# A change to a kernel

A Trainium2 kernel in raw Bass. Each change is traced through the code before it is run; then its result is given, and at the end why.

## The inputs

From the reference program:

~~~python
D_MODEL = 2048
BATCH = 1
SEQ = 512
DEPTH = 1
DEC_BATCH = 8
DEC_SEQ = 8
PAST_LEN = 4096
PAGE_SIZE = 128
A_HEAD = 64
A_WIDTH = D_MODEL // 2
A_HEADS = A_WIDTH // A_HEAD
A_DECAY_LORA = 64
A_ICL_LORA = 64
A_GATE_LORA = 160
A_GN_EPS = 64e-5
B_HEADS = 8
B_QK_HEAD = (D_MODEL // 2) // B_HEADS
B_V_HEAD = 2 * B_QK_HEAD
B_QK_WIDTH = B_HEADS * B_QK_HEAD
B_V_WIDTH = B_HEADS * B_V_HEAD
RET_CHUNK = 128
ROT_BASE = 10000.0
N_KEYS = 128
N_EXPERTS = N_KEYS * N_KEYS
PEER_HEADS = 8
PEER_QDIM = 256
PEER_TOPK = 16
PEER_BLOCK = 128
NORM_EPS = 1e-6
SHIFT_W = 3 * A_WIDTH + A_DECAY_LORA + A_ICL_LORA + A_GATE_LORA
A_SPLITS = [A_WIDTH, 2 * A_WIDTH, 3 * A_WIDTH, 3 * A_WIDTH + A_DECAY_LORA,
            3 * A_WIDTH + A_DECAY_LORA + A_ICL_LORA]
IN_SPLITS = [SHIFT_W, SHIFT_W + B_QK_WIDTH, SHIFT_W + 2 * B_QK_WIDTH,
             SHIFT_W + 2 * B_QK_WIDTH + B_V_WIDTH, SHIFT_W + 2 * B_QK_WIDTH + 2 * B_V_WIDTH]
IN_W = IN_SPLITS[-1] + 2 * D_MODEL
def setup_inputs(seed: int = 0) -> dict:
    key = jax.random.key(seed)
    ks = jax.random.split(key, 32)
    def nrm(k, shape, scale):
        return jax.random.normal(k, shape, F32) * scale
    L = DEPTH
    return {
        'x_prompt': nrm(ks[0], (BATCH, SEQ, D_MODEL), 1.0),
        'x_sample': nrm(ks[1], (DEC_BATCH, DEC_SEQ, D_MODEL), 1.0),
        'state_shift': nrm(ks[2], (L, DEC_BATCH, SHIFT_W), 1.0),
        'state_wkv': nrm(ks[3], (L, DEC_BATCH, A_HEADS, A_HEAD, A_HEAD), 0.3),
        'state_ret': nrm(ks[4], (L, DEC_BATCH, B_HEADS, B_QK_HEAD, B_V_HEAD), 0.3),
        'norm1': 1.0 + nrm(ks[5], (L, D_MODEL), 0.02),
        'w_in': nrm(ks[6], (L, D_MODEL, IN_W), D_MODEL ** -0.5),
        'mu_shift': jax.random.uniform(ks[7], (L, SHIFT_W), F32),
        'w0': jax.random.uniform(ks[8], (L, A_WIDTH), F32, -4.0, 1.0),
        'w_w2': nrm(ks[9], (L, A_DECAY_LORA, A_WIDTH), 0.1 * A_DECAY_LORA ** -0.5),
        'a0': nrm(ks[10], (L, A_WIDTH), 0.1),
        'w_a2': nrm(ks[11], (L, A_ICL_LORA, A_WIDTH), 0.1 * A_ICL_LORA ** -0.5),
        'w_g2': nrm(ks[12], (L, A_GATE_LORA, A_WIDTH), A_GATE_LORA ** -0.5),
        'k_k': 0.85 + nrm(ks[13], (L, A_WIDTH), 0.05),
        'k_a': 1.0 + nrm(ks[14], (L, A_WIDTH), 0.05),
        'r_k': nrm(ks[15], (L, A_WIDTH), 0.1),
        'lnx_w': 1.0 + nrm(ks[16], (L, A_WIDTH), 0.02),
        'lnx_b': nrm(ks[17], (L, A_WIDTH), 0.02),
        'w_pa': nrm(ks[18], (L, A_WIDTH, D_MODEL), A_WIDTH ** -0.5),
        'w_pb': nrm(ks[19], (L, B_V_WIDTH, D_MODEL), B_V_WIDTH ** -0.5),
        'w_out': nrm(ks[20], (L, D_MODEL, D_MODEL), D_MODEL ** -0.5),
        'norm2': 1.0 + nrm(ks[21], (L, D_MODEL), 0.02),
        'peer_wq': nrm(ks[22], (L, D_MODEL, PEER_HEADS * PEER_QDIM), D_MODEL ** -0.5),
        'peer_keys': nrm(ks[23], (L, PEER_HEADS, 2, N_KEYS, PEER_QDIM // 2), (PEER_QDIM // 2) ** -0.5),
        'peer_u': nrm(ks[24], (L, N_EXPERTS, D_MODEL), D_MODEL ** -0.5),
        'peer_v': nrm(ks[25], (L, N_EXPERTS, D_MODEL), PEER_HEADS ** -0.5),
        'norm_f': 1.0 + nrm(ks[26], (D_MODEL,), 0.02),
    }
def setup_inputs(seed=0):
    import zlib
    import numpy as np
    out = dict(_drawn_inputs(seed))
    spreads = {}
    factors = {'w_w2': 6.602, 'lnx_w': 10.471, 'lnx_b': 10.995, 'norm_f': 24.264, 'norm2': 9.109}
    for name, (base, spread) in spreads.items():
        noise = np.random.default_rng([zlib.crc32(name.encode()), seed]).standard_normal(out[name].shape)
        drawn = base * np.exp(spread * noise) if base else spread * noise
        out[name] = jnp.asarray(drawn.astype(out[name].dtype))
    for name, factor in factors.items():
        out[name] = (out[name] * factor).astype(out[name].dtype)
    return out
~~~

## The kernel

This version passes the check below. Parts that the changes do not touch are left out, as marked.

~~~python
from contextlib import ExitStack
import numpy as np
import concourse.bass as bass
from concourse import mybir
F32 = mybir.dt.float32
F32R = mybir.dt.float32r
U32 = mybir.dt.uint32
ALU = mybir.AluOpType
ACT = mybir.ActivationFunctionType
AX = mybir.AxisListType
P = 128
D = 2048
DC = D // P
TP = 512
NSEQ, LSEQ = 8, 8
TS = NSEQ * LSEQ
T = TP + TS
# ... lines 18 to 24 left out
PH = 8
NK = 128
TOPK = 16
NTT = -(-T // P)
# ... lines 29 to 32 left out
RC = 128
NRC = TP // RC
# ... lines 35 to 40 left out
class Steps:
    def __init__(self, sem, names):
        self.sem, self.names, self.n = sem, {x: k + 1 for k, x in enumerate(names)}, len(names)
        self.told = 0
    def ahead(self, eng):
# ... lines 46 to 56 left out
        self.tiles = [("l", n) for n in range(3)] + [(x, 0) for x in "rkv"]
# ... lines 58 to 74 left out
def project3(pe, out, wh, wl, ah, al, k=DC):
# ... lines 76 to 85 left out
    return nc.alloc_sbuf_tensor_at(name, shape, dt, offset=nc.sbuf_base - 4 * int(np.prod(shape[1:])))
def low(dve, out, whole, high):
    return dve.tensor_tensor(out, whole, high.bitcast(F32), ALU.subtract)
def norm_stage(nc, K, tag, src, dst, gain, load=None, store=None, parts=None):
    if parts:
        K.normed_by = src, gain
        return
    with ExitStack() as ctx:
        ld = [ctx.enter_context(nc.semaphore(tag + f"_loaded{q}")) for q in range(4)] if load is not None else []
        sq = ctx.enter_context(nc.semaphore(tag + "_squared"))
        ss = ctx.enter_context(nc.semaphore(tag + "_summed"))
        ms = ctx.enter_context(nc.semaphore(tag + "_mean"))
        rs = ctx.enter_context(nc.semaphore(tag + "_rstd"))
        dn = ctx.enter_context(nc.semaphore(tag + "_normed"))
        st = ctx.enter_context(nc.semaphore(tag + "_stored")) if store is not None else None
# ... lines 101 to 104 left out
        def _(sp):
            if load is not None:
                for q in range(4):
                    sp.dma_start(src[:, 4 * q:4 * q + 4, :], load[:, 4 * q:4 * q + 4, :]).then_inc(ld[q], 16)
# ... lines 109 to 139 left out
def inverse_plan():
    return [
# ... lines 142 to 145 left out
        ("D1", "G", "IF", "L", None, None),
        ("f8", "H", "E", None, "A", None),
        ("D2", "J", "A", "B", None, None),
        ("D", "L", "B", "G", None, None),
# ... lines 150 to 153 left out
        ("h", "L", "G", "B", None, None),
        ("Z", "J", "B", "Z", None, None),
    ]
def rwkv_stage(nc, K, a):
    with ExitStack() as ctx:
        def sb(name, shape):
            return ctx.enter_context(nc.sbuf_tensor("rwkv_" + name, shape, F32))
        def sem(name):
            return ctx.enter_context(nc.semaphore("rwkv_" + name))
# ... lines 163 to 169 stand in the diff
        par = sb("par", [P, PAIRS, 10])
        lmu = sb("lmu", [P, 3])
# ... lines 172 to 179 left out
        gbuf = sb("gbuf", [P, T])
        zx = sb("zx", [P, 3, 1 + TP + NSEQ * (LSEQ + 1)])
# ... lines 182 to 188 stand in the diff
        xm = sb("xm", [P, NCH, 4, C])
        edge = sb("edge", [P, NCH, 2, C])
# ... lines 191 to 194 left out
        big = um = cs[:, 0:NSEQ * HEAD].rearrange("p (b v) -> p b v", b=NSEQ)
        vm = cse[:, 0:NSEQ * HEAD].rearrange("p (b v) -> p b v", b=NSEQ)
        r1, y1 = kk[:, 0:HEAD], kk[:, HEAD:2 * HEAD]
# ... lines 198 to 200 left out
        ROWS2 = [slice(HEAD * h, HEAD * h + HEAD) for h in range(2)]
# ... lines 202 to 204 left out
        mats = {x: by_chunk(y) for x, y in zip("ABEGHJL", (rs, ks, kk, at, sg, cs, cse))}
        def part(x, c):
            return x[:, C * c:C * c + C]
# ... lines 208 to 220 left out
        v_s = Steps(sem("vector"), ["sh_r", "sh_k", "ksq", "sh_v", "cse", "max", "rp", "b", "pq", "bv"]
# ... lines 222 to 227 left out
        p_s = Steps(sem("pool"), ["kp"])
        made, copied, gate_out = sem("tile_made"), sem("tile_copied"), sem("gate_stored")
# ... lines 230 to 235 stand in the diff
        after.update({x: 1 for x in chain if x[0] in "RU"})
        points = ["w", "a", "g", "ss", "bon", "x"] + [x[0] for x in plan] + chain + ["sY", "sU", "sV", "sS"]
# ... lines 238 to 242 left out
        assert total == DC * per, total
        assert ends["bon"] == [0] and ends["U5"] + ends["R5"] == [1] and ends["sS"] == [2]
        consts = sem("consts")
        w_in, split_h, split_l = sem("tile_in"), sem("tile_high"), [sem("tile_low0"), sem("tile_low1")]
# ... lines 247 to 257 left out
        W, A = K.ps[:, 4:6, 0:HT], K.ps[:, 6:8, 0:HT]
# ... lines 259 to 261 left out
        def evacuate(act, z, src, n=P):
# ... lines 263 to 285 left out
        CONSTS = 16 * (7 + 2 * 6)
        block = ctx.enter_context(nc.Block())
# ... lines 288 to 302 stand in the diff
                        sp.dma_start(raw[:, :, :], src).then_inc(w_in, 16)
            load(0)
# ... lines 305 to 307 left out
            for h, r in enumerate(ROWS2):
                own = slice(C * h, C * h + C)
# ... lines 310 to 316 left out
            for n in range(1, 4):
                load(n)
# ... lines 319 to 338 left out
        def _(pool):
# ... lines 340 to 370 left out
            for i in range(PAIRS):
                pool.wait_ge(v_s.sem, v_s.of(i, "rp"))
                pool.wait_ge(a_s.sem, a_s.of(i, "exp"))
                pool.tensor_tensor(kf[:, :], kf[:, :], cs[:, :], ALU.mult).then_inc(p_s.step("kp"), 1)
# ... lines 375 to 377 left out
        @block.scalar
        def _(act):
# ... lines 380 to 387 stand in the diff
                    act.wait_ge(w_in, 16 * n + 16)
                    act.copy(wh[:, n % 2, :, 0:m], raw[:, :, 0:m]).then_inc(split_h, 1)
            def copy_out(n):
                x, j = tiles[n]
# ... lines 392 to 399 left out
                elif x == "g":
                    act.wait_ge(gate_out, 16 * j)
                    act.copy(halves(gbuf[:, :]), Z[n % 2]).then_inc(copied, 1)
# ... lines 403 to 416 left out
            for c in range(DC):
                act.copy(K.hn_high[:, c, :], K.hn[:, c, :]).then_inc(hn_h, 1)
# ... lines 419 to 431 left out
            for i in range(PAIRS):
# ... lines 433 to 436 left out
                act.copy(halves(gg[:, :]), W).then_inc(a_s.step("gg"), 1)
# ... lines 438 to 444 left out
                act.activation(cs[:, :], cs[:, :], ACT.Exp, scale=DECAY).then_inc(a_s.step("exp"), 1)
# ... lines 446 to 451 left out
                for j, (n, g) in enumerate(products):
                    name, _, _, to, _, _ = plan[n]
                    s = slice(GRP * g, GRP * g + GRP)
                    if to and name not in by_vector:
                        act.wait_ge(pe_s.sem, pe_s.of(i, label(n, g)))
                        src = X[j % 4][:, 0:GRP * C].rearrange("p (a b) -> p a b", a=GRP)
                        act.copy(zz[:, s, :] if to == "Z" else mats[to][:, s, :], src).then_inc(a_s.step(label(n, g)), 1)
# ... lines 459 to 461 left out
                for c in range(NCH - 1):
                    act.wait_ge(pe_s.sem, pe_s.of(i, f"Y{c}"))
                    act.copy(yy[:, c, :], X[2][:, 0:HEAD]).then_inc(a_s.step(f"Y{c}"), 1)
# ... lines 465 to 481 left out
        def _(pe):
            pe_s.ahead(pe)
            def project_pieces(lo, hi):
                for q in range(lo, hi):
# ... lines 486 to 489 left out
                    if c == 0:
                        pe.wait_ge(split_l[n % 2], n // 2 + 1)
# ... lines 492 to 521 left out
            for i in range(PAIRS):
# ... lines 523 to 545 left out
                for c in range(NCH):
# ... lines 547 to 557 left out
                    both(y[:, 2 * C:3 * C], part(vs, c), eye[:, :]).then_inc(pe_s.step(f"x{c}"), 1)
# ... lines 559 to 633 left out
                both(X[0], b, cs[:, 0:NSEQ * HEAD], stop=False)
                both(X[0], k, cse[:, 0:NSEQ * HEAD], start=False).then_inc(pe_s.step("sS"), 1)
# ... lines 636 to 641 left out
                    decay_rows(i + 1)
        @block.vector
# ... lines 644 to 651 stand in the diff
                    k = slice(4 * quarters[0], 4 * quarters[-1] + 4)
                    last = low(dve, wl[:, n % 2, k, 0:m], raw[:, k, 0:m], wh[:, n % 2, k, 0:m])
                    if 3 in quarters:
                        last.then_inc(split_l[n % 2], 1)
            lows(0)
            for c in range(DC):
                dve.wait_ge(hn_h, c + 1)
                low(dve, K.low[:, c, :], K.hn[:, c, :], K.hn_high[:, c, :]).then_inc(hn_l, 1)
            lows(1)
            dve.wait_ge(consts, CONSTS)
            for t, (n, out) in enumerate(((P, lo0), (P, lo1), (32, lo2))):
                lows(t + 2)
# ... lines 664 to 669 left out
            for i in range(PAIRS):
# ... lines 671 to 681 left out
                dve.tensor_tensor(ksq[:, :], kk[:, :], kk[:, :], ALU.mult).then_inc(v_s.step("ksq"), 1)
# ... lines 683 to 691 left out
                dve.tensor_tensor(cse[:, :], cs[:, :], sg[:, :], ALU.subtract).then_inc(v_s.step("cse"), 1)
# ... lines 693 to 710 left out
                dve.tensor_tensor(bb[:, :], kk[:, :], at[:, :], ALU.mult).then_inc(v_s.step("b"), 1)
# ... lines 712 to 719 left out
                dve.tensor_tensor(halves(ksq[:, :]), W, halves(vs[:, :]), ALU.mult).then_inc(v_s.step("bv"), 1)
# ... lines 721 to 821 left out
                dve.tensor_tensor(kk[:, :], kk[:, :], ksq[:, :], ALU.add)
                dve.drain()
                dve.tensor_tensor(oo[:, :], kk[:, :], gg[:, :], ALU.mult).then_inc(v_s.step("oa"), 1)
                dve.drain()
def ret_stage(nc, K, a):
    K.x1_at = nc.sbuf_base - 4 * DC * T
    K.hn_at = K.low.manual_sbuf_range[0]
    assert K.hn_high_at == K.x1_at
    K.high = K.hn_high
    with ExitStack() as ctx:
        def sb(name, shape, dt=F32):
            return ctx.enter_context(nc.sbuf_tensor("ret_" + name, shape, dt))
        def sem(name):
            return ctx.enter_context(nc.semaphore("ret_" + name))
# ... lines 836 to 851 stand in the diff
        ot, o2, gate, ob = (sb(x, [P, 2, T]) for x in ("ot", "o2", "gate", "ob"))
        rstd, gbuf = sb("rstd", [P, T]), sb("gbuf", [P, T])
# ... lines 854 to 859 left out
        tiles = [(x, 0) for x in TILES[:4]]
        for i in range(HB - 1):
# ... lines 862 to 867 stand in the diff
        for c in range(NRC):
            fill_of.update({f"o{c}": 3, f"R{c}": 4})
        fill_of[f"o{NRC}"] = 4
# ... lines 871 to 878 left out
        assert total == len(TILES) * DC
        def ended(i, x):
            return [4 + len(TILES) * i + t for t in ends[x]]
        pe_s = Steps(sem("tensor"), ["swq", "swk", "t0", "t1", "t2"]
                     + [f"s{c}" for c in range(NT)] + [x for c in range(NRC) for x in (f"o{c}", f"R{c}")]
                     + [f"o{NRC}"] + [f"RS{p}" for p in range(4)] + ["ss"])
        v_s = Steps(sem("vector"), ["q", "k"] + [f"s{c}" for c in range(NT)]
                    + [f"R{c}" for c in range(NRC)] + [f"RS{p}" for p in range(4)] + ["ms", "ob"])
        a_s = Steps(sem("scalar"), ["vt0", "vt1", "vt2"] + [f"o{c}" for c in range(NT)] + ["sq", "rstd"])
        w_in = [sem("w_in0"), sem("w_in1")]
        made, split_h, split_l, copied = sem("tile_made"), sem("weights_high"), sem("weights_low"), sem("tile_copied")
# ... lines 890 to 894 left out
        def chunk(c):
            return slice(RC * c, RC * c + (RC if c < NRC else TS))
        block = ctx.enter_context(nc.Block())
# ... lines 898 to 911 stand in the diff
                    if i >= 2:
                        sp.wait_ge(v_s.sem, v_s.of(i - 2, "ms"))
                    sp.dma_start(con[:, i % 2, :], a["c_ret"][i]).then_inc(cons[i % 2], 16)
            def state_in(i):
# ... lines 916 to 922 stand in the diff
            head_in(0)
            state_in(0)
            for n in range(2, 6):
                load(n)
            for i in range(HB):
                for t in range(len(TILES)):
                    n = 4 + len(TILES) * i + t
                    load(n + 2)
# ... lines 931 to 933 left out
                            state_in(i)
                    if tiles[n][0] == "G":
# ... lines 936 to 941 stand in the diff
            def pieces(lo, hi):
# ... lines 943 to 950 stand in the diff
                        t = slice(h * HT, (h + 1) * HT)
                        pe.matmul(z[:, h, :], w, K.high[:, c, t], start=(c == 0), stop=False)
                        pe.matmul(z[:, h, :], w, K.low[:, c, t], start=False, stop=False)
                    for h in range(2):
                        t = slice(h * HT, (h + 1) * HT)
                        last = pe.matmul(z[:, h, :], v, K.high[:, c, t], start=False, stop=(c == DC - 1))
# ... lines 957 to 960 left out
            def head(i):
# ... lines 962 to 993 left out
                for c in range(NRC):
                    pe.wait_ge(v_s.sem, v_s.of(i, f"R{c - 1}" if c else f"s{NRC}"))
# ... lines 996 to 1007 left out
                pe.wait_ge(a_s.sem, a_s.of(i, f"o{NRC - 1}"))
# ... lines 1009 to 1016 left out
                last.then_inc(pe_s.step(f"o{NRC}"), 1)
                fill(f"o{NRC}")
                for p in range(4):
                    pe.wait_ge(v_s.sem, v_s.of(i, f"R{NRC - 1}" if p < 3 else "RS0"))
                    for b in (2 * p, 2 * p + 1):
                        last = pe.matmul(X[1 + p % 3][:, VH * (b % 2):VH * (b % 2) + VH], kds[:, b, :],
                                         vt[0:TS, NRC, :], start=True, stop=True)
# ... lines 1024 to 1035 left out
        @block.scalar
        def _(act):
# ... lines 1038 to 1047 stand in the diff
                act.wait_ge(made, n + 1)
                z = Z[n % 2]
                if x == "q":
                    act.wait_ge(v_s.sem, v_s.of(j, "q", 1))
                    last = act.copy(halves(qr[:, :]), z)
                elif x == "k":
                    act.wait_ge(v_s.sem, v_s.of(j, "k", 1))
                    last = act.activation(halves(kr[:, :]), z, ACT.Copy, scale=float(P) ** -0.5)
                elif x in ("v0", "v1"):
                    act.wait_ge(pe_s.sem, pe_s.of(j, "t2", 1))
                    last = act.copy(halves(vf[:, int(x[1]), :]), z)
                elif x in ("g0", "g1"):
                    act.wait_ge(v_s.sem, v_s.of(j, "ob", 1))
                    last = act.activation(halves(gate[:, int(x[1]), :]), z, ACT.Silu)
                else:
# ... lines 1063 to 1069 stand in the diff
                part(n + 2)
            def head(i):
                def finished(x):
                    for n in ended(i, x):
                        part(n + 2)
                        tile_out(n)
                for k, x in enumerate(points):
                    if k:
                        finished(points[k - 1])
                    if x == "t2":
                        for b in range(2):
                            act.wait_ge(pe_s.sem, pe_s.of(i, f"t{b}"))
                            act.copy(vt[:, 2 * b:2 * b + 2, :], X[b].rearrange("p (c v) -> p c v", c=2))\
                                .then_inc(a_s.step(f"vt{b}"), 1)
                        act.wait_ge(pe_s.sem, pe_s.of(i, "t2"))
                        act.copy(vt[0:TS, NRC, :], X[2][0:TS, 0:VH]).then_inc(a_s.step("vt2"), 1)
                    elif x in [f"o{c}" for c in range(NT)]:
# ... lines 1087 to 1091 left out
                        if c == NRC:
# ... lines 1093 to 1101 left out
                act.dma_start(a["ret_out"][i, :, 0, :], rst[:, NRC % 2, :]).then_inc(stored, 16)
# ... lines 1103 to 1105 left out
            act.wait_ge(stored, 48 * HB + 48)
        @block.vector
# ... lines 1108 to 1117 stand in the diff
            def head(i):
                own = head_constants(i)
                def finished(x):
                    for n in ended(i, x):
                        part(n + 2)
# ... lines 1123 to 1189 left out
    K.gb_raw = K.gate_raw[DC:2 * DC]
    K.merged_into = m
def merge_b_stage(nc, K, a, m, m_low, oh, m_high):
    assert K.merged_into is m
    K.m_low, K.ob_high = m_low, oh
def out_stage(nc, K, a, m_high, m_low, x1):
    m, bh = K.merged_into, K.ob_high
    with ExitStack() as ctx:
        def sb(name, shape, dt=F32):
            return ctx.enter_context(nc.sbuf_tensor("mo_" + name, shape, dt))
        def sem(name):
            return ctx.enter_context(nc.semaphore("mo_" + name))
        todo = list(range(K.gates_made, 2 * DC))
        units = [("g", g) for g in todo] + [(x, j) for x in "abo" for j in range(DC)]
# ... lines 1204 to 1223 stand in the diff
        copied, stored = sem("gate_copied"), sem("gate_stored")
        opened, merged, m_h, m_l = sem("gate_opened"), sem("merged"), sem("m_high"), sem("m_low")
        added = sem("added")
        squared, summed, saved = sem("squared"), sem("squares_summed"), sem("x1_saved")
        block = ctx.enter_context(nc.Block())
# ... lines 1229 to 1233 left out
        def _(sp):
            def load(u):
                x, j = units[u]
                if x == "g":
# ... lines 1238 to 1245 stand in the diff
                    sp.wait_ge(merged, n - 1)
                if n in todo:
                    sp.wait_ge(stored, 16 * todo.index(n) + 16)
                sp.dma_start(side[:, n % 2, :], K.gate_raw[n]).then_inc(side_in[n % 2], 16)
# ... lines 1250 to 1260 stand in the diff
            for u, (x, j) in enumerate(units):
                if u + 2 < len(units):
                    load(u + 2)
# ... lines 1264 to 1271 left out
                if u == first["a"]:
                    sp.wait_ge(made, u)
                    for q in range(4):
                        sp.dma_start(ob[:, 4 * q:4 * q + 4, :].rearrange("p (i h) t -> p i h t", h=2),
                                     K.ob[2 * q:2 * q + 2].rearrange("i p h t -> p i h t")).then_inc(quarter_in[q], 16)
                if u == first["o"]:
                    sp.wait_ge(made, u)
                    for q in range(4):
                        sp.dma_start(x1[:, 4 * q:4 * q + 4, :], a["x"][:, 4 * q:4 * q + 4, :]).then_inc(quarter_in[q], 16)
# ... lines 1281 to 1286 left out
        def _(pe):
            for u, (x, j) in enumerate(units):
                bh_, bl_ = {"g": (K.high, K.low), "a": (oh, ol), "b": (bh, bl), "o": (mh, m_low)}[x]
                if u:
                    pe.wait_ge(split_l, u)
                if (x, j) == ("a", 0):
                    pe.wait_ge(oa_low, 1)
                if u >= 4:
                    y, k = units[u - 4]
                    if y == "g":
                        pe.wait_ge(copied, u - 3)
                    elif y == "o":
                        pe.wait_ge(added, k + 1)
                    else:
# ... lines 1301 to 1308 stand in the diff
                        pe.wait_ge(m_l, c + 1)
                    for h in range(2):
                        t = slice(h * HT, (h + 1) * HT)
                        pe.matmul(z[:, h, :], wh[:, c, :], bh_[:, c, t], start=(c == 0), stop=False)
                        pe.matmul(z[:, h, :], wh[:, c, :], bl_[:, c, t], start=False, stop=False)
                    for h in range(2):
                        t = slice(h * HT, (h + 1) * HT)
                        last = pe.matmul(z[:, h, :], wl[:, c, :], bh_[:, c, t], start=False, stop=(c == deep[x] - 1))
                last.then_inc(made, 1)
        @block.scalar
        def _(act):
            def part(u):
# ... lines 1321 to 1331 stand in the diff
            for u, (x, j) in enumerate(units):
                if x in "ab":
                    n = turn(x, j)
                    act.wait_ge(side_in[n % 2], 16 * (n // 2) + 16)
                    act.activation(side[:, n % 2, :], side[:, n % 2, :], ACT.Sigmoid).then_inc(opened, 1)
# ... lines 1337 to 1343 stand in the diff
                    if u >= 2:
                        act.wait_ge(stored, 16 * (u - 1))
                    act.copy(halves(spare[:, u % 2, :]), Z[u % 4]).then_inc(copied, 1)
                if x == "b":
                    act.wait_ge(merged, turn(x, j) + 1)
                    act.copy(mh[:, j, :], m[:, j, :]).then_inc(m_h, 1)
# ... lines 1350 to 1357 left out
        def _(dve):
            def part(u):
                x, _ = units[u]
                k = deep[x]
# ... lines 1362 to 1371 stand in the diff
            for u, (x, j) in enumerate(units):
                if x in "ab":
# ... lines 1374 to 1379 left out
                    else:
                        dve.tensor_tensor(own, own, Z[u % 4], ALU.mult)
                        dve.drain()
# ... lines 1383 to 1389 stand in the diff
                    part(u + 2)
                for c in ob_chunks(x, j):
                    dve.wait_ge(ob_high, c + 1)
                    low(dve, bl[:, c, :], ob[:, c, :], bh[:, c, :]).then_inc(ob_low, 1)
                if x == "b":
                    dve.wait_ge(m_h, j + 1)
                    low(dve, m_low[:, j, :], m[:, j, :], mh[:, j, :]).then_inc(m_l, 1)
# ... lines 1397 to 1401 left out
    K.top = top_v, top_i
def pick_stage(nc, K, a, top_v, top_i, slots):
    assert K.top == (top_v, top_i)
def gates_stage(nc, K, a, slots):
# ... lines 1406 to 1415 left out
    with ExitStack() as ctx:
        def sem(name):
            return ctx.enter_context(nc.semaphore("ah_" + name))
        def sb(name, shape, dt=F32):
            return ctx.enter_context(nc.sbuf_tensor("ah_" + name, shape, dt))
# ... lines 1421 to 1428 left out
        wh, base = over("wh", [P, 2, DC, P], base, F32R)
        wl, keys_at = over("wl", [P, 2, DC, P], base, F32R)
# ... lines 1431 to 1471 left out
        K.h = nc.dram_tensor("h_kept", (ROWS, P, T), F32, kind="Internal").ap()
# ... lines 1473 to 1494 left out
        def raw(p, n):
# ... lines 1496 to 1515 left out
        def _(sp):
# ... lines 1517 to 1542 left out
            def part(p, n):
                sp.dma_start(raw(p, n), a["peer_u"][PLAIN + 2 * p + n // 2, :, KH * (n % 2):KH * (n % 2) + KH, :])\
                    .then_inc((first_in if n % 2 == 0 else second_in)[p % 2], 16)
# ... lines 1546 to 1673 left out
        def _(act):
# ... lines 1675 to 1686 left out
            act.copy(wh[:, 0, :, :], w[:, :, :]).then_inc(first, 1)
            for c in range(DC):
                act.wait_ge(normed, c + 1)
                act.copy(K.hh[:, c, :], x1[:, c, :]).then_inc(n_high, 1)
            act.wait_ge(zeroed, 1)
            act.wait_ge(wt, 32)
            act.copy(wh[:, 1, :, :], w[:, :, :]).then_inc(first, 1)
            def route(i, last):
                for x in range(2):
                    act.wait_ge(pe_s.sem, pe_s.of(i, f"q{x}"))
                    act.copy(halves(qt[:, x, :]), K.ps[:, 2 * x:2 * x + 2, 0:HT]).then_inc(a_s.step(f"q{x}"), 1)
                    if last:
                        act.wait_ge(loaded[x], 16)
                        act.copy(uh[:, x, :, :], u[:, x, :, :]).then_inc(split, 1)
                        act.drain().then_inc(a_s.step(f"w{x}"), 1)
                    else:
                        act.wait_ge(wt, 32 * i + 16 * x + 48)
                        act.copy(wh[:, x, :, :], w[:, :, :]).then_inc(a_s.step(f"w{x}"), 1)
                for x in range(2):
# ... lines 1706 to 1708 left out
                    act.copy(sc[0:TS, x, 4, :], K.ps[0:TS, 5 + 2 * x, 0:NK]).then_inc(a_s.step(f"s{x}"), 1)
# ... lines 1710 to 1712 left out
            def tile(t, s, more):
# ... lines 1714 to 1716 left out
                if more:
                    act.wait_ge(loaded[s], turns16(t, s) + 16)
                    act.copy(uh[:, s, :, :], u[:, s, :, :]).then_inc(split, 1)
# ... lines 1720 to 1735 left out
            def high(j, source):
                act.copy(ring(uh, j), source).then_inc(split, 1)
            def chain_high(n, to):
                act.wait_ge(chained, n)
                act.copy(to[0], chain[:, :, :]).then_inc(t_high, 1)
# ... lines 1741 to 1745 left out
            act.copy(t3[0], alone[:, :, :]).then_inc(t_high, 1)
# ... lines 1747 to 1750 left out
            for p in range(PAIRED):
                for i, (name, _) in enumerate(order):
# ... lines 1753 to 1758 left out
                    if i == 4:
                        if p == 0:
                            act.wait_ge(lone, 2)
                        act.copy(p1[:, :], bank(7 * p)).then_inc(p1_kept, 1)
# ... lines 1763 to 1792 left out
        def _(dve):
# ... lines 1794 to 1802 left out
            low(dve, wl[:, 0, :, :], w[:, :, :], wh[:, 0, :, :]).then_inc(v_s.sem, 1)
            for c in range(DC):
                dve.wait_ge(n_high, c + 1)
                low(dve, K.hl[:, c, :], x1[:, c, :], K.hh[:, c, :]).then_inc(n_low, 1)
# ... lines 1807 to 1809 left out
            low(dve, wl[:, 1, :, :], w[:, :, :], wh[:, 1, :, :]).then_inc(v_s.sem, v_s.n - 1)
            dve.drain()
            def route(i, last):
                for x in range(2):
                    if last:
                        dve.wait_ge(split, x + 1)
                        low(dve, ul[:, x, :, :], u[:, x, :, :], uh[:, x, :, :]).then_inc(lowered, 1)
                        dve.drain().then_inc(v_s.step(f"w{x}"), 1)
                    else:
                        dve.wait_ge(a_s.sem, a_s.of(i, f"w{x}"))
                        low(dve, wl[:, x, :, :], w[:, :, :], wh[:, x, :, :]).then_inc(v_s.step(f"w{x}"), 1)
# ... lines 1821 to 1842 left out
            def tile(t, s, more):
                if more:
                    dve.wait_ge(split, t + 3)
                    low(dve, ul[:, s, :, :], u[:, s, :, :], uh[:, s, :, :]).then_inc(lowered, 1)
# ... lines 1847 to 1918 left out
            low(dve, t1[1], f, t1[0]).then_inc(t_low, 1)
# ... lines 1920 to 1924 left out
            low(dve, t2[1], f, t2[0]).then_inc(t_low, 1)
# ... lines 1926 to 1938 left out
            def part_lows(p, i):
# ... lines 1940 to 1943 left out
                low(dve, ring(ul, j), source, ring(uh, j)).then_inc(lowered, 1)
            for p in range(PAIRED):
                a11, a12, a21, a22 = (raw(p, n) for n in range(4))
                for i in range(7):
# ... lines 1948 to 1962 left out
                    if p == 0 and i == 2:
                        dve.wait_ge(t_high, 4)
                        low(dve, t4[1], f, t4[0]).then_inc(t_low, 1)
# ... lines 1966 to 1968 left out
def experts_stage(nc, K, a, x1):
    R, HD, W = 4, DC // 2, 512
    HALVES = 2 * ROWS // R
    FULL = TP // P
    with ExitStack() as ctx:
        def sb(name, shape, dt=F32):
            return ctx.enter_context(nc.sbuf_tensor("va_" + name, shape, dt))
        def sem(name):
            return ctx.enter_context(nc.semaphore("va_" + name))
# ... lines 1978 to 2043 left out
        def _(pe):
            pe.sem_inc(made, OUTS_HALF)
            def half(i, k, left):
# ... lines 2047 to 2051 left out
                for o, bank, m, w in outputs(k):
                    pe.wait_ge(added, OUTS_HALF * n + o + 1)
                    for j in range(R):
                        high, lows = (vh[:, k % 2, j, W * w:W * w + W], vl[:, k % 2, j, W * w:W * w + W])
# ... lines 2056 to 2074 left out
        def _(act):
            def high_v(i, k, j):
                act.wait_ge(v_in[j], 64 * i + 16 * k + 16)
                act.copy(vh[:, k % 2, j, :], v[:, j, :]).then_inc(v_high, 1)
            def high_h(t, s, j):
                act.wait_ge(weighed, t + 1)
                act.copy(hx[:, s, j, 0:T], h[:, j % 2, :]).then_inc(h_high, 1)
# ... lines 2082 to 2095 left out
        def _(dve):
            dve.sem_inc(added, 8)
            def low_v(p, s, j):
                dve.wait_ge(v_high, p + 1)
                low(dve, vl[:, s, j, :], v[:, j, :], vh[:, s, j, :]).then_inc(v_low, 1)
# ... lines 2101 to 2103 left out
            def low_h(t, s, j):
                dve.wait_ge(h_high, t + 1)
                low(dve, hx[:, s, j, T:T + TS], h[:, j % 2, TP:T], hx[:, s, j, TP:T])
                low(dve, hx[:, s, j, T + TS:2 * T], h[:, j % 2, 0:TP], hx[:, s, j, 0:TP]).then_inc(h_low, 1)
# ... lines 2108 to 2112 left out
            def half(i, k, left):
                n = 4 * i + k
                for o, bank, m, w in outputs(k):
                    part = y[:, m, 2 * W * (k % 2) + W * w:2 * W * (k % 2) + W * w + W]
                    dve.wait_ge(made, OUTS_HALF * n + o + OUTS_HALF + 1)
                    dve.tensor_tensor(part, part, Z[bank], ALU.add).then_inc(added, 1)
# ... lines 2119 to 2232 left out
def build(nc, a):
    K = Kit()
    with ExitStack() as ctx:
        K.ps = ctx.enter_context(nc.psum_tensor("ps", [P, 8, 512], F32))
        K.ones = ctx.enter_context(nc.sbuf_tensor("ones", [P, P], F32))
        K.ident = ctx.enter_context(nc.sbuf_tensor("ident", [P, P], F32))
        K.half30 = ctx.enter_context(nc.sbuf_tensor("half30", [P, 1], F32))
        K.hn = ctx.enter_context(nc.sbuf_tensor("hn", [P, DC, T], F32))
        K.low, m_high, K.hh = (overlaid(nc, n, [P, DC, T]) for n in ("hn_low", "m_high", "hn2_high"))
        K.oa = nc.dram_tensor("oa", (PAIRS, P, T), F32, kind="Internal").ap()
        K.ob = nc.dram_tensor("ob", (HB, P, 2, T), F32, kind="Internal").ap()
        g1 = ctx.enter_context(nc.sbuf_tensor("g1", [P, DC], F32))
        s_c = ctx.enter_context(nc.semaphore("constants"))
        s_1 = ctx.enter_context(nc.semaphore("ones_made"))
# ... lines 2247 to 2256 left out
        with nc.sbuf_tensor("x1a", [P, DC, T], F32) as xt:
# ... lines 2258 to 2260 left out
        K.high, ob_high = (overlaid(nc, n, [P, DC, T]) for n in ("hn_high", "ob_high"))
        K.gb = nc.dram_tensor("gb", (DC, P, T), F32, kind="Internal").ap()
        ret_stage(nc, K, a)
        g2 = ctx.enter_context(nc.sbuf_tensor("g2", [P, 2, DC], F32))
        with nc.sbuf_tensor("m", [P, DC, T], F32) as m:
# ... lines 2266 to 2269 left out
        s_g = ctx.enter_context(nc.semaphore("gains"))
# ... lines 2271 to 2276 left out
        K.gates = nc.dram_tensor("gates", (P, T // TC, ROWS, TC), F32, kind="Internal").ap()
        with nc.sbuf_tensor("hn2_low", [P, DC, T], F32R) as K.hl:
            with nc.sbuf_tensor("hn2", [P, DC, T], F32) as hn2:
                norm_stage(nc, K, "n2", x1, hn2, g2[:, 0, :], parts=(K.hh, K.hl))
            with nc.sbuf_tensor("slots", [P, 3, NTT * P], F32) as slots:
                with (nc.sbuf_tensor("top_v", [P, NTT, 2 * PH, TOPK], F32) as top_v,
                      nc.sbuf_tensor("top_i", [P, NTT, 2 * PH, TOPK], F32) as top_i):
# ... lines 2284 to 2287 left out
        with nc.sbuf_tensor("y_sb", [P, DC, T], F32) as y:
# ... lines 2289 to 2308 left out
~~~

## The check

Each version is built for the chip and then run in the instruction-level simulator with its race detector on. The run must end, and the outputs must be finite and agree with the reference within bounds. A version can fail by a data race, a semaphore race, a deadlock, NaN or inf, wrong values, a read of memory that it has not written, or a refusal by the build. The simulator fills memory that was never written with NaN and refuses most reads of bytes that still belong to an earlier tile.

## Change 1, to the kernel above

~~~diff
--- before.py
+++ after.py
@@ -163,7 +163,6 @@
         K.hn_high = ctx.enter_context(nc.sbuf_tensor("rwkv_hn_high", [P, DC, T], F32R))
         K.hn_high_at = nc.sbuf_base - 4 * DC * T
         raw = sb("w", [P, DC, P])
-        wh, wl = (ctx.enter_context(nc.sbuf_tensor("rwkv_" + n, [P, 2, DC, P], F32R)) for n in ("wh", "wl"))
         low2 = sb("low2", [P, 2 * P])
         low3 = sb("low3", [32, P])
         s0 = sb("s0", [P, NSEQ, HEAD])
@@ -182,7 +181,12 @@
         dif = sb("dif", [P, T])
         rs, ks, vs = sb("rs", [P, T]), sb("ks", [P, T]), sb("vs", [P, T])
         lo0, lo1, lo2 = sb("lo0", [P, T]), sb("lo1", [P, T]), sb("lo2", [32, T])
-        kk, ksq, cs, cse = sb("kk", [P, T]), sb("ksq", [P, T]), sb("cs", [P, T]), sb("cse", [P, T])
+        kk, ksq, cs = sb("kk", [P, T]), sb("ksq", [P, T]), sb("cs", [P, T])
+        K.weights_at = K.hn_high_at + 2 * 4 * DC * T + 4 * 2 * DC
+        sb("gap", [P, (K.weights_at + 8 * DC * P - nc.sbuf_base) // 4])
+        wh, wl = (ctx.enter_context(nc.sbuf_tensor("rwkv_" + n, [P, 2, DC, P], F32R)) for n in ("wh", "wl"))
+        K.tile_high, K.tile_low = wh, wl
+        cse = sb("cse", [P, T])
         sg, at, winc, gg = sb("sg", [P, T]), sb("at", [P, T]), sb("winc", [P, T]), sb("gg", [P, T])
         kf, bb, rk = sb("kf", [P, T]), sb("bb", [P, T]), sg
         pq = sb("pq", [P, NCH, 2, C])
@@ -230,6 +234,7 @@
         rows_in, rows_out = Steps(sem("rows_in"), "rkv"), Steps(sem("rows_out"), "rkv")
         stream = Stream(PAIRS, "rkv")
         tiles, number, per = stream.tiles, stream.number, 3
+        ahead = tiles + [("next", 0)]
         K.gates_made = stream.gates
         K.gate_raw = nc.dram_tensor("gate_raw", (2 * DC, P, T), F32, kind="Internal").ap()
         after = {"w": 2, "a": 2, "g": 2, "ss": 8, "bon": 7, "sY": 1, "sU": 2, "sS": 8}
@@ -288,15 +293,17 @@
         @block.sync
         def _(sp):
             def load(n):
-                if n < len(tiles):
-                    x, j = tiles[n]
+                if n < len(ahead):
+                    x, j = ahead[n]
                     if n:
                         sp.wait_ge(split_l[(n - 1) % 2], (n - 1) // 2 + 1)
                     if x == "l":
                         m = min(LORA - P * j, P)
                         sp.dma_start(raw[:, :, 0:m], a["w_lora"][:, :, P * j:P * j + m]).then_inc(w_in, 16)
                     else:
-                        if x == "g":
+                        if x == "next":
+                            src = a["w_ret"][0, 0]
+                        elif x == "g":
                             src = a["w_ga"][j] if j < DC else a["w_gb"][j - DC]
                         else:
                             src = a["w_rkv"][j, "rkv".index(x)]
@@ -380,8 +387,8 @@
             a_s.ahead(act)
             act.sem_inc(stored, 48)
             def high(n):
-                if n < len(tiles):
-                    x, j = tiles[n]
+                if n < len(ahead):
+                    x, j = ahead[n]
                     m = min(LORA - P * j, P) if x == "l" else P
                     if n >= 2:
                         act.wait_ge(made, n - 1)
@@ -644,8 +651,8 @@
         def _(dve):
             v_s.ahead(dve)
             def lows(n, quarters=range(4)):
-                if n < len(tiles):
-                    x, j = tiles[n]
+                if n < len(ahead):
+                    x, j = ahead[n]
                     m = min(LORA - P * j, P) if x == "l" else P
                     if 0 in quarters:
                         dve.wait_ge(split_h, n + 1)
@@ -836,16 +843,19 @@
         TILES = ["q", "k", "v0", "v1", "g0", "g1"]
         FILL = 4
         NT = NRC + 1
-        raw = sb("w", [P, 2, DC, P])
-        wh, wl = sb("wh", [P, 2, DC, P], F32R), sb("wl", [P, 2, DC, P], F32R)
         vf = sb("vf", [P, 2, T])
         con = sb("con", [P, 2, RET_CON])
         cos, sin, perm = sb("cos", [P, T]), sb("sin", [P, T]), sb("perm", [P, P])
         qr, kr, tmp = sb("qr", [P, T]), sb("kr", [P, T]), sb("tmp", [P, T])
         qt, kt, qd = sb("qt", [P, T]), sb("kt", [P, T]), sb("qd", [P, T])
         vt = sb("vt", [P, NRC + 1, VH])
+        kd = sb("kd", [P, NRC, P])
+        sb("gap", [P, (K.weights_at - nc.sbuf_base) // 4])
+        sb("weights", [P, 3, 2, DC, P])
+        raw = nc.alloc_sbuf_tensor_at("ret_w", [P, 2, DC, P], F32, offset=K.weights_at)
+        wh, wl = K.tile_high, K.tile_low
+        K.tile_raw = raw
         sm = sb("sm", [P, NRC + 1, RC])
-        kd = sb("kd", [P, NRC, P])
         kds = sb("kds", [TS, NSEQ, P])
         rst = sb("rst", [P, 2, VH])
         r0, rout = sb("r0", [P, NSEQ, VH]), sb("rout", [P, NSEQ, VH])
@@ -862,6 +872,8 @@
             tiles += [(x, i) for x in TILES[4:]] + [(x, i + 1) for x in TILES[:4]]
         tiles += [(x, HB - 1) for x in TILES[4:]] + [("G", K.gates_made + g) for g in range(FILL)]
         K.gates_made += FILL
+        ahead = tiles + [("G", K.gates_made), ("G", K.gates_made + 1)]
+        SPLIT = len(tiles) + 1
         number = tiles.index
         fill_of = {"lead": 6, "swq": 3, "swk": 6, "t2": 5}
         fill_of.update({f"s{c}": 4 for c in range(NT)})
@@ -898,14 +910,14 @@
         @block.sync
         def _(sp):
             def load(n):
-                if n < len(tiles):
-                    x, j = tiles[n]
+                if n < len(ahead):
+                    x, j = ahead[n]
                     if x == "G":
                         src = a["w_ga"][j] if j < DC else a["w_gb"][j - DC]
                     else:
                         src = a["w_ret"][j, TILES.index(x)]
-                    if n >= 2:
-                        sp.wait_ge(split_l, n - 1)
+                    if n >= 3:
+                        sp.wait_ge(split_l, n - 2)
                     sp.dma_start(raw[:, n % 2, :, :], src).then_inc(w_in[n % 2], 16)
             def head_in(i):
                 if i < HB:
@@ -916,7 +928,6 @@
                 if i:
                     sp.wait_ge(v_s.sem, v_s.of(i - 1, "RS3"))
                 sp.dma_start(r0[:, :, :], a["ret_in"][i]).then_inc(r0s, 16)
-            load(0)
             load(1)
             for dst, src in ((perm, "c_perm"), (cos, "c_cos"), (sin, "c_sin")):
                 sp.dma_start(dst[:, :], a[src]).then_inc(consts, 16)
@@ -936,6 +947,7 @@
                         sp.wait_ge(copied, n + 1)
                         sp.dma_start(K.gate_raw[tiles[n][1]], gbuf[:, :]).then_inc(gate_out, 16)
             sp.wait_ge(gate_out, 16 * FILL)
+            sp.wait_ge(w_in[1], 8 * len(ahead))
         @block.tensor
         def _(pe):
             pe_s.ahead(pe)
@@ -943,8 +955,8 @@
                 for m in range(lo, hi):
                     n, c = m // DC, m % DC
                     z, w, v = Z[n % 2], wh[:, n % 2, c, :], wl[:, n % 2, c, :]
-                    if c == 0:
-                        pe.wait_ge(split_l, n + 1)
+                    if c == 0 and n:
+                        pe.wait_ge(split_l, n)
                         if n >= 2:
                             pe.wait_ge(copied, n - 1)
                     for h in range(2):
@@ -1038,10 +1050,10 @@
             a_s.ahead(act)
             act.sem_inc(stored, 48)
             def part(n):
-                if n < len(tiles):
+                if n < SPLIT:
                     if n >= 2:
                         act.wait_ge(made, n - 1)
-                    act.wait_ge(w_in[n % 2], 16 * (n // 2) + 16)
+                    act.wait_ge(w_in[n % 2], 16 * ((n + 1) // 2))
                     act.copy(wh[:, n % 2, :, :], raw[:, n % 2, :, :]).then_inc(split_h, 1)
             def tile_out(n):
                 x, j = tiles[n]
@@ -1063,7 +1075,6 @@
                     act.wait_ge(gate_out, 16 * (j - K.gates_made + FILL))
                     last = act.copy(halves(gbuf[:, :]), z)
                 last.then_inc(copied, 1)
-            part(0)
             part(1)
             for n in range(4):
                 tile_out(n)
@@ -1108,10 +1119,9 @@
         def _(dve):
             v_s.ahead(dve)
             def part(n):
-                if n < len(tiles):
-                    dve.wait_ge(split_h, n + 1)
+                if n < SPLIT:
+                    dve.wait_ge(split_h, n)
                     low(dve, wl[:, n % 2, :, :], raw[:, n % 2, :, :], wh[:, n % 2, :, :]).then_inc(split_l, 1)
-            part(0)
             for n in range(1, 6):
                 part(n)
             dve.wait_ge(consts, 48)
@@ -1204,20 +1214,21 @@
         deep = {"g": DC, "a": PAIRS, "b": DC, "o": DC}
         weights = {"a": a["w_pa"], "b": a["w_pb"], "o": a["w_out"]}
         first = {x: units.index((x, 0)) for x in "abo"}
+        assert nc.sbuf_base == K.weights_at
+        sb("weights", [P, 3, 2, DC, P])
+        raw, high, lows = K.tile_raw, K.tile_high, K.tile_low
         oa_at = nc.sbuf_base
         oh, oa = sb("oa_high", [P, PAIRS, T], F32R), sb("oa", [P, PAIRS, T])
         ol = overlaid(nc, "mo_oa_low", [P, PAIRS, T])
         mh = nc.alloc_sbuf_tensor_at("mo_m_high", [P, DC, T], F32R, offset=oa_at)
         ob = nc.alloc_sbuf_tensor_at("mo_ob", [P, DC, T], F32, offset=K.hn_at)
         bl = nc.alloc_sbuf_tensor_at("mo_ob_low", [P, DC, T], F32R, offset=K.hn_at)
-        raw, high, lows = (sb(n, [P, 2, DC, P], dt) for n, dt in (("w", F32), ("high", F32R), ("low", F32R)))
         side, spare = sb("side", [P, 2, T]), sb("spare", [P, 2, T])
         K.ssq = sb("square_sums", [P, T])
         K.x1 = nc.dram_tensor("x1_kept", (P, DC, T), F32, kind="Internal").ap()
         Z = [K.ps[:, 2 * n:2 * n + 2, 0:HT] for n in range(4)]
         w_in, side_in = [sem("w_in0"), sem("w_in1")], [sem("side_in0"), sem("side_in1")]
-        lead_h, lead_l = sem("lead_high"), sem("lead_low")
-        quarter_in = [sem(f"lead_ob_x_quarter{q}_in") for q in range(4)]
+        quarter_in = [sem(f"ob_x_quarter{q}_in") for q in range(4)]
         oa_in, oa_high, oa_low = sem("oa_in"), sem("oa_high"), sem("oa_low")
         ob_high, ob_low = sem("ob_high"), sem("ob_low")
         split_h, split_l, made = sem("weights_high"), sem("weights_low"), sem("made")
@@ -1238,8 +1249,8 @@
                     src = a["w_ga"][j] if j < DC else a["w_gb"][j - DC]
                 else:
                     src = weights[x][j]
-                if u >= 2:
-                    sp.wait_ge(split_l, u - 1)
+                if u >= 3:
+                    sp.wait_ge(split_l, u - 2)
                 sp.dma_start(raw[:, u % 2, 0:deep[x], :], src).then_inc(w_in[u % 2], 16)
             def load_gate(n):
                 if n >= 2:
@@ -1250,11 +1261,6 @@
             def save(j):
                 sp.wait_ge(added, j + 1)
                 sp.dma_start(K.x1[:, j, :], x1[:, j, :]).then_inc(saved, 16)
-            g = units[0][1]
-            lead = a["w_ga"][g] if g < DC else a["w_gb"][g - DC]
-            for q in range(4):
-                sp.dma_start(raw[:, 0, 4 * q:4 * q + 4, :], lead[:, 4 * q:4 * q + 4, :]).then_inc(quarter_in[q], 16)
-            load(1)
             for q in range(2):
                 sp.dma_start(oa[:, 4 * q:4 * q + 4, :], K.oa[4 * q:4 * q + 4].rearrange("i p t -> p i t"))\
                     .then_inc(oa_in, 16)
@@ -1301,8 +1307,6 @@
                         pe.wait_ge(merged, turn(y, k) + 1)
                 z, wh, wl = Z[u % 4], high[:, u % 2, :, :], lows[:, u % 2, :, :]
                 for c in range(deep[x]):
-                    if u == 0 and c % 4 == 0:
-                        pe.wait_ge(lead_l, c // 4 + 1)
                     if (x, j) == ("b", 0):
                         pe.wait_ge(ob_low, c + 1)
                     if (x, j) == ("o", 0):
@@ -1321,11 +1325,8 @@
                 x, _ = units[u]
                 if u >= 2:
                     act.wait_ge(made, u - 1)
-                act.wait_ge(w_in[u % 2], 16 * ((u + 1) // 2))
+                    act.wait_ge(w_in[u % 2], 16 * (u // 2))
                 act.copy(high[:, u % 2, 0:deep[x], :], raw[:, u % 2, 0:deep[x], :]).then_inc(split_h, 1)
-            for q in range(4):
-                act.wait_ge(quarter_in[q], 16)
-                act.copy(high[:, 0, 4 * q:4 * q + 4, :], raw[:, 0, 4 * q:4 * q + 4, :]).then_inc(lead_h, 1)
             part(1)
             act.wait_ge(oa_in, 32)
             act.copy(oh[:, :, :], oa[:, :, :]).then_inc(oa_high, 1)
@@ -1337,7 +1338,7 @@
                 if u + 2 < len(units):
                     part(u + 2)
                 for c in ob_chunks(x, j):
-                    act.wait_ge(quarter_in[c // 4], 32)
+                    act.wait_ge(quarter_in[c // 4], 16)
                     act.copy(bh[:, c, :], ob[:, c, :]).then_inc(ob_high, 1)
                 if x == "g":
                     act.wait_ge(made, u + 1)
@@ -1362,10 +1363,6 @@
                 dve.wait_ge(split_h, u)
                 low(dve, lows[:, u % 2, 0:k, :], raw[:, u % 2, 0:k, :], high[:, u % 2, 0:k, :]).then_inc(split_l, 1)
             dve.memset(K.ssq[:, :], 0.0)
-            for q in range(4):
-                dve.wait_ge(lead_h, q + 1)
-                k = slice(4 * q, 4 * q + 4)
-                low(dve, lows[:, 0, k, :], raw[:, 0, k, :], high[:, 0, k, :]).then_inc(lead_l, 1)
             part(1)
             dve.wait_ge(oa_high, 1)
             low(dve, ol[:, :, :], oa[:, :, :], oh[:, :, :]).then_inc(oa_low, 1)
@@ -1383,7 +1380,7 @@
                         dve.tensor_tensor(m[:, j, :], m[:, j, :], side[:, n % 2, :], ALU.add).then_inc(merged, 1)
                 if x == "o":
                     dve.wait_ge(made, u + 1)
-                    dve.wait_ge(quarter_in[j // 4], 48)
+                    dve.wait_ge(quarter_in[j // 4], 32)
                     own = halves(x1[:, j, :])
                     dve.tensor_tensor(own, own, Z[u % 4], ALU.add).then_inc(added, 1)
                 if u + 2 < len(units):
~~~

### Trace

1. Diff walk, in order.
 - rwkv: `wh, wl` move behind a `gap` tensor to a fixed address `K.weights_at + 8*DC*P`, are exported as `K.tile_high/K.tile_low`, and `cse` follows them.
 - rwkv: `ahead = tiles + [("next", 0)]`, used as the guard in `load`, `high` and `lows`. The extra source is `a["w_ret"][0, 0]`.
 - ret: `kd` moves up, then `gap`, then a `weights` reservation of [P,3,2,DC,P]. `raw` is placed at `K.weights_at`, and `wh, wl` come from rwkv.
 - ret: `ahead` gains two G tiles and `SPLIT = len(tiles) + 1`. Tile 0 is neither loaded nor split. The counts of `split_l`, `split_h` and `w_in` change, and a last wait on `w_in[1]` is added.
 - out: the same three buffers, reserved first. The lead loads, lead splits and `load(1)` go away. The counts of `w_in`, `split_l` and `quarter_in` change.

2. Addresses. T = 576, so `4*DC*T` = 36864 bytes. `K.weights_at` = hn_high_at + 73728 + 128. One [P,2,DC,P] fp32 tensor is 16384 bytes, and `8*DC*P` = 16384. In rwkv `gap` ends at weights_at + 16384, so wh is [+16384, +32768) and wl is [+32768, +49152). The `weights` reservation is 3*16384 = 49152 bytes from weights_at. With `raw` in the first third, the three do not overlap and all lie inside the reservation.

3. Is the gap positive in ret? `assert K.hn_high_at == K.x1_at` with `K.x1_at = nc.sbuf_base - 4*DC*T` puts the base at hn_high_at + 36864. Room is 36992. Ahead of the gap stand vf 4608, cos/sin/perm 5120, qr/kr/tmp 6912, qt/kt/qd 6912, vt 5120 and kd 2048, together 30720, plus con at 8*RET_CON. That leaves 6272 for con. RET_CON is left out, so the printed lines show no overflow.

4. Is the gap positive in rwkv? Room from the end of hn_high is 36864 + 128 + 16384 = 53376. The printed tensors (raw 8192, low2 1024, low3 512, s0 2048, par and lmu 332, gbuf 2304, zx 7020, dif 2304, nine of 2304 bytes) sum to 44472. Lines 172 to 179 are left out and may use up to 8904. The stage total cannot be formed either.

5. Does out's `assert nc.sbuf_base == K.weights_at` hold? The base after ret returns to hn_high_at + 36864. `g2` adds 2*16*4 = 128 and `m` adds 36864, giving exactly weights_at. The assert agrees with the printed allocations. Neither g2 nor m reaches the weights, so the contents survive from ret to out. The total of out is unchanged, so `K.ssq` keeps its address.

6. Does the slot of "next" match ret's tile 0? The assert `total == DC * per` with per = 3 gives 3 tiles for each of 8 pairs, plus 6 leading ones: 30. "next" is n = 30, slot 0, and ret's tile 0 reads `wh[:, 0]`. `TILES[0]` is "q", so `w_ret[0,0]` is the right source.

7. rwkv counts for n = 30. `load(30)` waits `split_l[1]` ≥ 29//2+1 = 15; the odd tiles 1..29 are 15 increments. `high(30)` waits `made` ≥ 29, meaning tile 28, the former user of slot 0, is finished, and `w_in` ≥ 496, which is 31 loads. `lows(30)` waits `split_h` ≥ 31. The later calls are left out; their guards `if n < len(tiles)` indicate calls that run past the end, but no printed line proves that n = 30 is reached on all three engines.

8. Can ret's PE read tile 0 unordered? `if c == 0 and n:` drops the wait for n = 0. The writes were issued in rwkv's block. `K.high` and `K.low` are written in that same block by the Scalar and Vector engines and read here with no semaphore of their own; tile 0 depends on the block boundary. The nested `copied` wait needs n ≥ 2 and is untouched.

9. ret, first trips. `load(1)` gives w_in[1] = 16; `part(1)` waits 16*((1+1)//2) = 16. `load(2)` has no wait, and slot 0 of raw has no earlier reader in this block. `part(2)` waits w_in[0] ≥ 16, and `made` ≥ 1 protects wh slot 0 from tile 0's readers. `load(3)` waits `split_l` ≥ 1, part 1 being the last reader of raw slot 1. The DVE waits `split_h` ≥ n, and part n is the nth increment. PE for n = 1 waits `split_l` ≥ 1. Middle, n = 20: load waits 18, the split of tile 18; part waits w_in[0] ≥ 160, and the even loads 2..20 number 10.

10. ret, the end. Tiles are 4 + 7*6 + 2 + 4 = 52, `ahead` is 54 and SPLIT is 53. The sync loop reaches n = 51, hence `load(53)`, waiting `split_l` ≥ 51. `part(52)` comes from `finished` with n = 50 and waits w_in[0] ≥ 16*26; the even loads 2..52 are 26. `part(53)` is skipped. The final wait is `8*len(ahead)` = 432; the odd loads 1..53 are 27*16 = 432. The Trainium skill's DMA page says that only the full increment means landed data. Successive loads of one slot are separated by the split, so two in-flight transfers do not mix on one semaphore.

11. Handover to out. After `K.gates_made += FILL`, tiles 52 and 53 are the gates at gates_made and gates_made + 1. These equal `units[0]` and `units[1]`, since `todo` starts at the same number. Tile 52 is split in slot 0; tile 53 is raw in slot 1. The parities match.

12. Removed lead waits in out. PE u = 0 reads slot 0, finished in ret. ACT `part(1)` reads raw slot 1, landed by step 10's wait, and writes high slot 1, whose tile 51 was consumed in ret. `part(2)` waits `made` ≥ 1 before overwriting slot 0, and w_in[0] ≥ 16 from `load(2)`. `part(3)` waits w_in[1] ≥ 16 from `load(3)`, now the first on that semaphore. `part(5)` waits 32, the second load.

13. Does the looser `load(u)` wait overwrite unread raw? `load(3)` waits `split_l` ≥ 1, and part(1) is the first increment. `load(u)` needs part(u-2), which is increment u-2. `load(2)` overwrites raw slot 0, whose split was finished in ret. The last load waits in the same way.

14. `quarter_in`: only the ob load (16) and the x load (32) remain. ACT waits 16 for ob and DVE waits 32 for x1, one transfer per quarter in each case. The x loads start after `made` ≥ first["o"], so the "b" units that needed ob are finished. `mh` at the moved `oa_at` still covers exactly oh plus oa, 36864 bytes.

15. Weighing. Every printed count closes and no fault was found. The riskiest new access is out's unguarded `part(1)` read of raw slot 1, closed by `sp.wait_ge(w_in[1], 8 * len(ahead))`. Left over are space in rwkv and the unseen calls that must reach n = 30. The version is expected to pass.

Verdict before the run: it passes the check (chance of passing: 84 in 100).

### Result

The version passed the check. It also gave the right result on a Trainium2 chip.

## Why change 1 passed

A near version read memory that it had not written, or went out of bounds:

~~~text
RuntimeError: Attempt to read data for sbuf tensor ret_wh (id: 83) accessed memory that's potentially conflicting with
  - rwkv_wh (line 187, 
~~~

From that version to this one:

~~~diff
--- before.py
+++ after.py
@@ -186,4 +186,5 @@
         sb("gap", [P, (K.weights_at + 8 * DC * P - nc.sbuf_base) // 4])
         wh, wl = (ctx.enter_context(nc.sbuf_tensor("rwkv_" + n, [P, 2, DC, P], F32R)) for n in ("wh", "wl"))
+        K.tile_high, K.tile_low = wh, wl
         cse = sb("cse", [P, T])
         sg, at, winc, gg = sb("sg", [P, T]), sb("at", [P, T]), sb("winc", [P, T]), sb("gg", [P, T])
@@ -851,6 +852,8 @@
         kd = sb("kd", [P, NRC, P])
         sb("gap", [P, (K.weights_at - nc.sbuf_base) // 4])
-        raw = sb("w", [P, 2, DC, P])
-        wh, wl = sb("wh", [P, 2, DC, P], F32R), sb("wl", [P, 2, DC, P], F32R)
+        sb("weights", [P, 3, 2, DC, P])
+        raw = nc.alloc_sbuf_tensor_at("ret_w", [P, 2, DC, P], F32, offset=K.weights_at)
+        wh, wl = K.tile_high, K.tile_low
+        K.tile_raw = raw
         sm = sb("sm", [P, NRC + 1, RC])
         kds = sb("kds", [TS, NSEQ, P])
@@ -1213,5 +1216,6 @@
         first = {x: units.index((x, 0)) for x in "abo"}
         assert nc.sbuf_base == K.weights_at
-        raw, high, lows = (sb(n, [P, 2, DC, P], dt) for n, dt in (("w", F32), ("high", F32R), ("low", F32R)))
+        sb("weights", [P, 3, 2, DC, P])
+        raw, high, lows = K.tile_raw, K.tile_high, K.tile_low
         oa_at = nc.sbuf_base
         oh, oa = sb("oa_high", [P, PAIRS, T], F32R), sb("oa", [P, PAIRS, T])
~~~

The likeliest break is ret's tile 0. It is no longer loaded or split there, yet `pieces` reads `wh[:, 0]` and `wl[:, 0]` with no wait, because of `if c == 0 and n:`. rwkv wrote those bytes as ("next", 0), n = 30, slot 0, from `a["w_ret"][0, 0]`.

The addresses agree in both versions. rwkv's wh starts at weights_at + 16384, and the near version's `sb("w", ...)` takes 16384 bytes before its own `wh`. What differs is the tensor through which the bytes are read. The near run refused a read through ret_wh as potentially conflicting with rwkv_wh. The passing lines `K.tile_high, K.tile_low = wh, wl` and `wh, wl = K.tile_high, K.tile_low` keep the writer's own tensor. `sb("weights", [P, 3, 2, DC, P])` reserves the 49152 bytes so that no later tensor takes them.

The out stage follows the same pattern: `raw, high, lows = K.tile_raw, K.tile_high, K.tile_low` reads tile 52 in high and low slot 0 and tile 53 in raw slot 1. The near version's fresh tensors there would likely have been refused too (not run).

The deciding rule comes from the message and the stated check: most reads of bytes that still belong to an earlier tensor are refused, as this one was. The near layout on a chip: not run.

The trace in hindsight. The forecast was right. Step 6 (slot and source) with steps 2, 5, 10 and 11 decided that the data is in place.

The checker's ownership rule was never tested. Step 1 records that ret's wh and wl "come from rwkv" and step 2 that the addresses agree, but no step says why the same tensor objects are needed, and step 15 ranks the raw slot 1 read above the tile 0 read.

Steps 3, 4 and 7 rested on left-out lines: RET_CON (8*RET_CON within 6272 bytes), up to 8904 bytes in rwkv, and the calls reaching n = 30. The count of 30 tiles in step 6 also leans on the unprinted `Stream`. The pass settles that these fit and that tile 30 is produced, and the chip result supports the unguarded reads across the stage boundary.

To carry over. When a stage prefetches data for the next one in raw Bass, check slot, source and semaphore counts, and also that the reader uses the writer's tensor object with its bytes reserved, since the simulator refuses most reads, through a fresh tensor at the same address, of bytes that only the earlier tensor has written.
